# A change to a kernel

A Trainium2 kernel in raw Bass. Each change is traced through the code before it is run; then its result is given, and at the end why.

## The inputs

From the reference program:

~~~python
D_MODEL = 1024
BATCH = 1
SEQ = 256
DEPTH = 1
GRID_W = 64
CTX_LEN = 256
A_HEADS = 8
A_HEAD_DIM = 64
D_A = A_HEADS * A_HEAD_DIM
LORA_W = 64
LORA_A = 64
LORA_G = 128
B_HEADS = 8
B_HEAD_DIM = 64
D_B = B_HEADS * B_HEAD_DIM
WIN_H = 8
WIN_W = 16
N_EXPERTS = 16
N_GROUPS = 4
EXPERTS_PER_GROUP = N_EXPERTS // N_GROUPS
TOP_K = 2
D_EXPERT = 512
RMS_EPS = 1e-6
GN_EPS = 64e-5
IN_SPLITS = (D_A, D_A, D_A, 2 * LORA_W, 2 * LORA_A, LORA_G, D_B, D_B, D_B, D_MODEL, D_MODEL)
IN_COLS = sum(IN_SPLITS)
IN_OFFSETS = tuple(int(o) for o in np.cumsum(IN_SPLITS)[:-1])
DEPTH_2 = 2
HEAD_DIM = 64
Q_BLOCK = 128
MIX_W = 256
N_BRANCH = 4
SB_HEADS = 4
NSA_HEADS = 4
NSA_GATES = 3
CMP_LEN = 32
CMP_STRIDE = 16
SEL_LEN = 64
SEL_TOPK = 16
WINDOW = 512
RET_HEADS = 4
RET_CHUNK = 128
GLA_HEADS = 4
GLA_DK = 32
GLA_DV = 64
GLA_LOWRANK = 16
GLA_TAU = 16.0
GLA_CHUNK = 64
PEER_HEADS = 8
N_KEYS = 128
N_EXPERTS_2 = N_KEYS * N_KEYS
PEER_TOPK = 16
PEER_QDIM = 256
PEER_BLOCK = 128
LN_EPS = 1e-5
def setup_inputs(seed=0):
    out = dict(first_inputs(seed))
    for name, value in second_inputs(seed + 1).items():
        if name != "x":
            out[name + "_2"] = value
    return out
def setup_inputs(seed=0):
    import zlib
    import numpy as np
    out = dict(_drawn_inputs(seed))
    spreads = {}
    factors = {'rw_w_lora_b': 4.612,
     'rw_k_a': 3.291,
     'rw_ln_g': 3.457,
     'rw_ln_b': 5.805,
     'na_q_g': 6.798,
     'na_k_g': 8.0,
     'na_rpb': 3.301,
     'nsa_cmp_pos_2': 5.32,
     'ret_gn_g_2': 26.851,
     'ret_gn_b_2': 25.591,
     'gla_w_alpha_2': 4.84,
     'gla_b_alpha_2': 8.0,
     'gla_norm_g_2': 24.931,
     'nsa_cmp_wk_2': 3.187}
    for name, (base, spread) in spreads.items():
        noise = np.random.default_rng([zlib.crc32(name.encode()), seed]).standard_normal(out[name].shape)
        drawn = base * np.exp(spread * noise) if base else spread * noise
        out[name] = jnp.asarray(drawn.astype(out[name].dtype))
    for name, factor in factors.items():
        out[name] = (out[name] * factor).astype(out[name].dtype)
    return out
~~~

## The kernel

This version passes the check below. Parts that the changes do not touch are left out, as marked.

~~~python
from contextlib import ExitStack
import numpy as np
import concourse.bass as bass
from concourse import mybir
F32 = mybir.dt.float32
F32R = mybir.dt.float32r
U32 = mybir.dt.uint32
I32 = mybir.dt.int32
ALU = mybir.AluOpType
ACT = mybir.ActivationFunctionType
AX = mybir.AxisListType.X
P = 128
D = 1024
KT = D // P
SEQ = 256
CTX = 256
ALL = CTX + SEQ
TT = SEQ // P
TILE = 2048
RING = 6
COLUMNS = (slice(0, TILE // 2), slice(TILE // 2, TILE))
NH = 8
HD = 64
# ... lines 24 to 32 left out
class Stage:
    def __init__(self, nc, name):
        self.nc, self.name, self.sems, self.count = nc, name, {}, {}
    def __getitem__(self, what):
        if what not in self.sems:
            self.sems[what] = self.nc.alloc_semaphore(f"{self.name}_{what}")
# ... lines 39 to 43 left out
    def link(self, eng, ins, what):
        ins.then_inc(self[what], 1)
        self.count[what] += 1
        eng.wait_ge(self[what], self.count[what])
# ... lines 48 to 50 left out
class Core:
    def __init__(self, nc, ctx):
        self.nc, self.ctx = nc, ctx
        self.bank = [ctx.enter_context(nc.psum_tensor(f"bank{i}", [P, 512], F32)) for i in range(8)]
        self.ring = ctx.enter_context(nc.sbuf_tensor("ring", [P, RING, TILE], F32))
    def keep(self, name, shape, dt=F32):
        return self.ctx.enter_context(self.nc.sbuf_tensor(name, shape, dt))
# ... lines 58 to 87 left out
    S = Stage(nc, name)
# ... lines 89 to 95 left out
def product(pe, out, terms):
    for n, (lhsT, rhs) in enumerate(terms):
        ins = pe.matmul(out, lhsT, rhs, start=(n == 0), stop=(n == len(terms) - 1))
    return ins
# ... lines 100 to 111 left out
    S = Stage(C.nc, name)
# ... lines 113 to 122 left out
def linear(C, name, tiles, jobs, kt=KT, extra=None, pairs=(), ahead=(), lead=None, loaded=0, ring=RING, beside=None):
    nc = C.nc
    S = Stage(nc, name)
    by = []
    for j, job in enumerate(jobs):
# ... lines 128 to 140 left out
        _, _, cols, turned, _, _, n, _, _, _ = jobs[j]
# ... lines 142 to 242 left out
def norm(C, name, rows, eps, centred=False, ahead=()):
    nc = C.nc
    S = Stage(nc, name)
    n = rows[0][4]
    with ExitStack() as local:
        work = local.enter_context(nc.sbuf_tensor(name + "_work", [P, KT, n], F32))
        cent = local.enter_context(nc.sbuf_tensor(name + "_cent", [P, KT, n], F32)) if centred else None
        mean = local.enter_context(nc.sbuf_tensor(name + "_mean", [P, n], F32))
        rstd = local.enter_context(nc.sbuf_tensor(name + "_rstd", [P, n], F32))
# ... lines 252 to 309 left out
MOD_REST = 16
# ... lines 311 to 314 left out
    S = Stage(nc, "opening")
    early = 4
    ones = C.sq["ones"]
    both = lambda a, k: a[:, k % 4, :]
    with ExitStack() as local:
        row = local.enter_context(nc.sbuf_tensor("mod_rows", [2, MOD_FIRST * 256], F32))
        rstd = local.enter_context(nc.sbuf_tensor("x_rstd", [P, ALL], F32))
# ... lines 322 to 409 left out
    S = Stage(nc, "heads")
    bank = C.bank
    kk = W["kk"]
    with ExitStack() as local:
        sb = lambda name, shape: local.enter_context(nc.sbuf_tensor(name, shape, F32))
        sq = sb("head_sq", [P, 10, 512])
# ... lines 416 to 498 left out
def delta(C, Z, W, B):
# ... lines 500 to 504 left out
    CC = 2
    bank = C.bank
# ... lines 507 to 521 left out
    V, yT = Z["v"], W["y"]
# ... lines 523 to 535 left out
    with nc.Block() as block:
        @block.tensor
        def _(pe):
# ... lines 539 to 569 left out
            for step in range(STEPS):
# ... lines 571 to 573 left out
                for d in range(2):
# ... lines 575 to 580 left out
                    for q in range(2):
# ... lines 582 to 587 left out
                        for p in range(2 * q, 2 * q + 2):
                            for n, src in enumerate((bb, kn)):
                                for i, c in quads:
# ... lines 591 to 593 left out
                                    if latent:
                                        pe.matmul(out.rearrange("p (a t) -> p a t", a=2), src[half(i), d, p, half(c)],
                                                  query, start=True, stop=True)
# ... lines 597 to 753 left out
        def _(act):
# ... lines 755 to 759 left out
            def gains(n):
                S = stages[n]
                for d in range(2):
# ... lines 763 to 765 left out
                    for p in range(PAIRS):
                        ins = act.activation(W["a"][:, d, p, :], rate_bank(n, d)[:, p * P:(p + 1) * P], ACT.Sigmoid,
                                             bias=C.v["a0"][:, 4 * d + p:4 * d + p + 1])
                    ins.then_inc(S["a"], 1)
            def decays(n):
                S = stages[n]
                for d in range(2):
# ... lines 773 to 775 left out
                    for dst, scale in ((ein, 1.0), (eneg, -1.0)):
                        act.activation(dst[:, d, :, :].rearrange("p a c -> p (a c)"), bank[4 + d][:, :], ACT.Exp,
                                       scale=scale).then_inc(S["decays"], 1)
# ... lines 779 to 781 left out
            for step in range(STEPS):
# ... lines 783 to 812 left out
                for b in range(4):
                    act.wait_ge(S["solved"], b + 1)
                    act.activation(NT[:, 4 * b:4 * b + 4, :], bank[b][:, :].rearrange("p (u t) -> p u t", u=4), ACT.Copy,
                                   scale=-1.0).then_inc(S["nt"], 1)
# ... lines 817 to 828 left out
        def _(dve):
# ... lines 830 to 842 left out
            def operands(n, d):
                S = stages[n]
                parts = lambda a: a.rearrange("p a (c t) -> p a c t", c=CC)
                query, key, grown = parts(qr[:, d, :, 0:P]), parts(W["kk"][:, :, tok(n, d)]), parts(ein[:, d, :, :])
# ... lines 847 to 872 left out
            for step in range(STEPS):
# ... lines 874 to 878 left out
                def tails(d):
                    decay = whole(d).unsqueeze(3).broadcast_to([P, PAIRS, CC, CH])
                    parts = lambda a: a[:, d, :, :].rearrange("p a (c t) -> p a c t", c=CC)
# ... lines 882 to 964 left out
def head_norm(C, name, src, dst, eps, gain, shift, centred, nt=PAIRS, cols=SEQ):
    nc = C.nc
    S = Stage(nc, name)
    half = nt * cols // 512
    with ExitStack() as local:
        work = local.enter_context(nc.sbuf_tensor(name + "_w", [P, nt * cols], F32))
        root = local.enter_context(nc.sbuf_tensor(name + "_r", [P, nt * cols], F32))
        s2 = src[:, :, :].rearrange("p a c -> p (a c)")
        d2 = dst[:, :, :].rearrange("p a c -> p (a c)")
        with nc.Block() as block:
# ... lines 975 to 985 left out
            def _(act):
# ... lines 987 to 991 left out
                for i in range(half):
                    act.wait_ge(S["square_sum"], i + 1)
                    act.activation(root[:, i * 512:(i + 1) * 512], C.bank[4 + i][:, :], ACT.Sqrt, scale=1.0 / HD,
                                   bias=C.eps[eps]).then_inc(S["root"], 1)
# ... lines 996 to 1019 left out
def close(C, A, Z, y, ya, yb, gates, xT, mod):
    nc = C.nc
    S = Stage(nc, "close")
    bank = C.bank
# ... lines 1024 to 1026 left out
    rk, vT, sq = Z["q"], Z["kb"][:, 0:2, :], Z["kb"][:, 2:4, :]
    vT2 = vT.rearrange("p a (b c) -> p (a b) c", b=2)
    with ExitStack() as local:
        sb = lambda name, shape, dt=F32: local.enter_context(nc.sbuf_tensor(name, shape, dt))
        gb = sb("g_lora", [P, NH * HD])
        pick, back, root = sb("y_pick", [P, 12, ROWS1]), sb("y_back", [NH, PAIRS, P]), sb("y_root", [NH, SEQ])
# ... lines 1033 to 1206 left out
def na_attention(C, A, Z, qn, kn, yb):
    nc = C.nc
    S = Stage(nc, "na")
    units = [(h, t) for h in range(NH) for t in range(TT)]
    N = len(units)
    scale = HD ** -0.5
    with ExitStack() as local:
        sb = lambda name, shape: local.enter_context(nc.sbuf_tensor(name, shape, F32))
        bias = sb("na_bias", [P, 3, SEQ])
# ... lines 1216 to 1220 left out
        with nc.Block() as block:
# ... lines 1222 to 1235 left out
            def _(pe):
                def scores(n):
                    h, t = units[n]
                    r, p = slice(HD * (h % 2), HD * (h % 2) + HD), h // 2
                    if n >= 2:
                        pe.wait_ge(S["biased"], n - 1)
                    pe.matmul(C.bank[n % 2][:, :], qn[r, p, t * P:(t + 1) * P], kn[r, p, :],
                              start=True, stop=True).then_inc(S["scores"], 1)
# ... lines 1244 to 1269 left out
            def _(act):
                def exp(n):
                    act.wait_ge(S["max"], n + 1)
                    act.activation(sc[:, n % 3, :], sc[:, n % 3, :], ACT.Exp, bias=mx[:, n:n + 1],
                                   accum_out=rs[:, n:n + 1]).then_inc(S["exp"], 1)
# ... lines 1275 to 1314 left out
def moe(C, A, h2, xT, mod):
    nc = C.nc
    S = Stage(nc, "moe")
# ... lines 1318 to 1338 left out
    with ExitStack() as local:
        sb = lambda name, shape, dt=F32: local.enter_context(nc.sbuf_tensor(name, shape, dt))
# ... lines 1341 to 1374 left out
        sums = lambda s, c: C.bank[4 + 2 * (s % 2) + c]
        with nc.Block() as block:
# ... lines 1377 to 1575 left out
            def _(dve):
# ... lines 1577 to 1611 left out
                spread = lambda a: flat8(a).unsqueeze(2).broadcast_to([P, TT * 4, 4])
# ... lines 1613 to 1691 left out
def first_block(C, A, xT, consts):
    nc = C.nc
    with ExitStack() as outer:
        sb = lambda name, shape: outer.enter_context(nc.sbuf_tensor(name, shape, F32))
# ... lines 1696 to 1705 left out
        with ExitStack() as mid:
# ... lines 1707 to 1711 left out
            with ExitStack() as local:
# ... lines 1713 to 1717 left out
                sums = local.enter_context(nc.sbuf_tensor("mod_sums", [P, 2 * MOD_REST], F32))
# ... lines 1719 to 1721 left out
                def lead_high(S, act):
                    for k in range(KT):
                        for c, gain, q in sides:
                            ins = act.activation(h[0][:, k, c], xn[:, k, c], ACT.Identity, scale=gain[:, k:k + 1],
                                                 bias=mod[:, k:k + 1, q])
# ... lines 1727 to 1758 left out
                        S.link(dve, dve.tensor_tensor(mod[:, a:, 0], sums[:, :], M["bias"][:, a:], ALU.add), "mod")
# ... lines 1760 to 1784 left out
            with ExitStack() as local:
                sl = lambda name, shape: local.enter_context(nc.sbuf_tensor(name, shape, F32))
                W = {"kk": C.ring[:, 5, :].rearrange("p (a c) -> p a c", a=PAIRS),
# ... lines 1788 to 1823 left out
TOPK = 16
PH = 8
KEYS = 128
DN_ALPHA = 4.0 ** 0.25
TILES2 = 29
MIX_AHEAD = 3
# ... lines 1830 to 1832 left out
def mixers(C, A, l_, v2, V, xT, mg, o, spare):
    nc = C.nc
    S = Stage(nc, "mix")
    GATES = 13
    TS = MIX_AHEAD
    JOBS = 2 * TILES2
    STRAIGHT = (2, 5, 8, 11)
    scale = HD ** -0.5
# ... lines 1841 to 1845 left out
    bank = C.bank
# ... lines 1847 to 1850 left out
    with ExitStack() as local:
        sb = lambda name, shape, dt=F32: local.enter_context(nc.sbuf_tensor("x_" + name, shape, dt))
        Z = {n: sb(n, [P, 2, SEQ]) for n in ("sq", "sk", "sv", "rq", "rk", "rv", "rg", "gv", "gr", "nq", "nk", "nvx")}
# ... lines 1854 to 1889 left out
        work = {2: Z["rq"], 3: Z["rk"]}
        root = {2: Z["rv"], 3: Z["gv"]}
# ... lines 1892 to 1909 left out
        with nc.Block() as block:
# ... lines 1911 to 1938 left out
            def _(pe):
# ... lines 1940 to 2081 left out
                def scores(n):
                    t, h = units[n]
                    if n:
                        pe.wait_ge(S["biased"], n)
                    else:
                        pe.wait_ge(S["cmp_pT"], 2)
                        pe.wait_ge(S["doubled"], 32)
                    for b in range(2):
                        ins = pe.matmul(bank[5][:, b * SEQ:(b + 1) * SEQ], Z["nq"][rows(h), h // 2, t * P:(t + 1) * P],
                                        Z["nk"][rows(h), b, :], start=True, stop=True)
                    ins.then_inc(S["scores"], 1)
# ... lines 2093 to 2135 left out
            def _(act):
# ... lines 2137 to 2243 left out
                def exp(n):
                    act.wait_ge(S["max"], n + 1)
                    for b in range(2):
                        part = sc[:, n % 2, b * SEQ:(b + 1) * SEQ]
                        ins = act.activation(part, part, ACT.Exp, bias=mx[:, n, b:b + 1], accum_out=rs[:, n, b:b + 1])
                    ins.then_inc(S["exp"], 1)
# ... lines 2250 to 2284 left out
            def _(dve):
# ... lines 2286 to 2291 left out
                def take(j):
                    n, q = j // 2, j % 2
                    dve.wait_ge(S["job"], j + 1)
# ... lines 2295 to 2306 left out
                def first():
# ... lines 2308 to 2315 left out
                    for q in range(2):
                        for h in (2 * q, 2 * q + 1):
                            dve.wait_ge(S["sums"], h + 1)
                            S.link(dve, dve.tensor_tensor(z[:, h, :], z[:, h, :], bank[3 + h % 2][:, :], ALU.add), "added")
# ... lines 2320 to 2372 left out
                    dve.scalar_tensor_tensor(out=flat(branch[2]), in0=bank[3][:, :], scalar=-1.0 / HD, in1=flat(branch[2]),
                                             op0=ALU.mult, op1=ALU.add).then_inc(S["centred"], 1)
# ... lines 2375 to 2377 left out
                    for n, (i, gain) in enumerate(((3, V["gla_g"]), (2, V["gn_g"]))):
                        dve.wait_ge(S["root"], n + 1)
# ... lines 2380 to 2391 left out
                def second():
# ... lines 2393 to 2409 left out
                    dve.tensor_tensor(pc[:, :, :], pc[:, :, :], wide(cm[:, :]), ALU.subtract).then_inc(S["cmp_s"], 1)
# ... lines 2411 to 2426 left out
                def begin(n):
                    dve.wait_ge(S["scores"], n + 1)
# ... lines 2429 to 2436 left out
                def normalise(n):
                    t, h = units[n]
                    dve.wait_ge(S["exp"], n + 1)
                    L(dve.reciprocal(rs[:, n, :], rs[:, n, :]))
                    L(dve.tensor_tensor(rs[:, n, :], rs[:, n, :], ng[:, t, 3 * h + 1:3 * h + 3], ALU.mult))
                    for b in range(2):
                        part = sc[:, n % 2, b * SEQ:(b + 1) * SEQ]
                        dve.tensor_scalar(part, part, rs[:, n, b:b + 1], None, ALU.mult).then_inc(S["probs"], 1)
# ... lines 2445 to 2468 left out
def merge(C, A, l_, V, xT, mg, o):
    nc = C.nc
    S = Stage(nc, "merge")
    NB = 4
    PAIR = KT // 2
    bank = C.bank
# ... lines 2475 to 2477 left out
    work = mg[:, 0:KT, :]
    mean, rstd = mg[:, KT, :], mg[:, KT + 1, :]
    with ExitStack() as local:
        sb = lambda name, shape: local.enter_context(nc.sbuf_tensor(name, shape, F32R))
        mh = sb("merged_halves", [P, 2, KT, SEQ])
        w2 = sb("merge_weights", [P, 4, 2, TILE // 2])
        with nc.Block() as block:
            @block.sync
            def _(sp):
                for n in range(BRANCH_AHEAD, NB):
                    sp.dma_start(branch_tile(C, n), A["w_branch"][l_ * 4 + n, :, :]).then_inc(S[f"loaded{n}"], 16)
                for n in range(NB, 2 * NB):
                    if n >= RING:
                        sp.wait_ge(S["pair"], PAIR * (n - RING + 1))
                    sp.dma_start(branch_tile(C, n), A["w_out2"][l_ * 4 + n - NB, :, :]).then_inc(S[f"loaded{n}"], 16)
                sp.wait_ge(S["low"], 2 * NB)
                for n in range(WQ_AHEAD):
                    sp.dma_start(query_tile(C, n), A["peer_wq"][l_ * 8 + n, :, :]).then_inc(S["ahead"], 16)
                sp.wait_ge(S["ahead"], 16 * WQ_AHEAD)
            @block.tensor
            def _(pe):
                for i in range(NB):
                    for b in range(PAIR):
                        if i:
                            pe.wait_ge(S["gated"], PAIR * (i - 1) + b + 1)
                        if i >= BRANCH_AHEAD:
                            pe.wait_ge(S[f"loaded{i}"], 16)
# ... lines 2505 to 2509 left out
                def column_sum(m):
                    pe.wait_ge(S["x"], m + 1)
                    ins = pe.matmul(bank[4][:, 0:SEQ], C.sq["ones"], xT[:, m, :], start=(m == 0), stop=(m == KT - 1))
                    return ins
                for m in range(KT):
# ... lines 2515 to 2525 left out
                    ins.then_inc(S["job"], 1)
                    if m:
                        column_sum(m - 1)
                column_sum(KT - 1).then_inc(S["sum"], 1)
                for k in range(KT):
                    if k % 2 == 0:
                        pe.wait_ge(S["squares"], k // 2 + 1)
                    ins = pe.matmul(bank[5][:, 0:SEQ], C.sq["ones"], work[:, k, :], start=(k == 0), stop=(k == KT - 1))
                ins.then_inc(S["square_sum"], 1)
            @block.scalar
            def _(act):
                def high(p):
                    n = NB + p // 2
                    if p % 2 == 0:
                        act.wait_ge(S[f"loaded{n}"], 16)
                    if p >= 4:
                        act.wait_ge(S["job"], p - 3)
                    act.activation(w2[:, p % 4, 0, :], branch_tile(C, n)[:, COLUMNS[p % 2]], ACT.Copy).then_inc(S["high"], 1)
# ... lines 2544 to 2550 left out
                act.wait_ge(S["sum"], 1)
                act.activation(mean, bank[4][:, 0:SEQ], ACT.Copy, scale=1.0 / D).then_inc(S["mean"], 1)
                for b in range(PAIR):
                    act.wait_ge(S["centred"], b + 1)
                    act.activation(two(work, 2 * b), two(xT, 2 * b), ACT.Square).then_inc(S["squares"], 1)
                act.wait_ge(S["square_sum"], 1)
                act.activation(rstd, bank[5][:, 0:SEQ], ACT.Sqrt, scale=1.0 / D, bias=C.eps[2]).then_inc(S["root"], 1)
                for k in range(KT):
                    act.wait_ge(S["scaled"], k + 1)
# ... lines 2560 to 2562 left out
            def _(dve):
                def low(p):
                    dve.wait_ge(S["high"], p + 1)
                    dve.tensor_tensor(w2[:, p % 4, 1, :], branch_tile(C, NB + p // 2)[:, COLUMNS[p % 2]],
                                      w2[:, p % 4, 0, :].bitcast(F32), ALU.subtract).then_inc(S["low"], 1)
# ... lines 2568 to 2570 left out
                def total(i, b):
                    dve.wait_ge(S["gated"], PAIR * i + b + 1)
                    if i > 1:
                        dve.wait_ge(S["added"], PAIR * (i - 2) + b + 1)
                    dve.tensor_tensor(gate(i, b), gate(i, b), gate(i - 1, b), ALU.add)\
                       .then_inc(S["merged" if i == 3 else "added"], 1)
                def merged_low(b):
                    dve.wait_ge(S["merged_high"], b + 1)
                    dve.tensor_tensor(two(mh[:, 1, :, :], 2 * b), merged(b), two(mh[:, 0, :, :], 2 * b).bitcast(F32),
                                      ALU.subtract).then_inc(S["merged_low"], 1)
# ... lines 2581 to 2596 left out
                for m in range(KT):
                    if m + 4 < KT:
                        low(m + 4)
                    dve.wait_ge(S["job"], m + 1)
                    dve.scalar_tensor_tensor(out=xT[:, m, :], in0=xT[:, m, :], scalar=DN_ALPHA, in1=bank[m % 4][:, 0:SEQ],
                                             op0=ALU.mult, op1=ALU.add).then_inc(S["x"], 1)
                dve.wait_ge(S["mean"], 1)
                for b in range(PAIR):
                    x = xT[:, 2 * b:2 * b + 2, :]
                    dve.tensor_tensor(x, x, mean.unsqueeze(1).broadcast_to([P, 2, SEQ]), ALU.subtract)\
                       .then_inc(S["centred"], 1)
                dve.wait_ge(S["root"], 1)
                S.link(dve, dve.reciprocal(rstd, rstd), "inverse")
                for k in range(KT):
                    dve.wait_ge(S["squares"], k // 2 + 1)
                    dve.scalar_tensor_tensor(out=xT[:, k, :], in0=xT[:, k, :], scalar=V["ln1_g"][:, k:k + 1], in1=rstd,
                                             op0=ALU.mult, op1=ALU.mult).then_inc(S["scaled"], 1)
        S.close()
WQ_SLOT = 3
WQ_AHEAD = 3
def query_tile(C, n):
    return C.ring[:, WQ_SLOT + n % WQ_AHEAD, :]
def peer(C, A, l_, x1, spare, V):
    nc = C.nc
    S = Stage(nc, "peer")
    U = TT * PH
# ... lines 2623 to 2650 stand in the diff
        diag = sb("peer_diag", [P, 2, GK, P])
        top = sb("peer_top", [P, 2, TOPK])
        ti = sb("peer_ti", [P, 2, TOPK], U32)
        tf = sb("peer_tf", [P, 2, TOPK])
        cand = sb("peer_cand", [P, TOPK * TOPK])
        spot = sb("peer_spot", [P, TOPK * TOPK])
        bi = sb("peer_bi", [P, TOPK], U32)
        part = sb("peer_part", [P, 2, TOPK], U32)
        pf = sb("peer_pf", [P, 2, TOPK])
        iota = sb("peer_iota", [P, TOPK])
        gate = sb("peer_gate", [P, U, TOPK])
        chosen = sb("peer_chosen", [P, TOPK])
        den = sb("peer_den", [P, U])
        inv = sb("peer_inv", [P, U])
        index = sb("peer_index", [P, U, TOPK], U32)
        acts = sb("peer_act", [P, 2, TOPK])
        gel = sb("peer_gelu", [P, 2, GK])
# ... lines 2668 to 2673 stand in the diff
            return max([i for i in range(j) if place[i] == place[j]], default=None)
        def row(j):
            return places[place[j]]
        def landed(eng, j):
            eng.wait_ge(S[f"row{place[j]}"], 16 * use[j])
        qbank = lambda j: C.bank[2 + j % 2][:, 0:SEQ]
        sbank = lambda h: C.bank[4 + h % 2]
        with nc.Block() as block:
# ... lines 2682 to 2690 stand in the diff
                sp.wait_ge(S["ahead"], 16 * MIX_AHEAD)
            @block.gpsimd
            def _(pool):
                pool.iota(iota[:, :], pattern=[[1, TOPK]], base=0, channel_multiplier=0,
                          allow_small_or_imprecise_dtypes=True).then_inc(S["iota"], 1)
                for j in range(ROWS):
# ... lines 2697 to 2702 stand in the diff
                        pool.wait_ge(S["sums"], earlier(j) + 1)
                    pool.indirect_dma_start(
                        out=row(j), out_offset=None, in_=A["peer_uv"],
                        in_offset=bass.IndirectOffsetOnAxis(ap=index[:, g, k:k + 1], axis=0))\
                        .then_inc(S[f"row{place[j]}"], 16)
            @block.tensor
            def _(pe):
                def job(j):
# ... lines 2711 to 2723 stand in the diff
                        for q in range(2):
                            ins = pe.matmul(sbank(h)[:, (2 * t + q) * P:(2 * t + q + 1) * P],
                                            qv[:, 2 * h + q, t * P:(t + 1) * P], keys[:, 2 * h + q, :],
                                            start=True, stop=True)
                    ins.then_inc(S["scores"], 1)
                def turn_rows(t):
                    if t:
                        pe.wait_ge(S["x_out"], 2)
                    for k in range(KT):
# ... lines 2733 to 2739 stand in the diff
                        turn_rows(j // 2)
                        scores(j // 2)
                    if j in (6, 8):
                        scores(j // 2 - 1)
# ... lines 2744 to 2765 stand in the diff
                    for i in range(size):
                        j = j0 + i
                        for c in range(2):
                            ins = pe.matmul(C.bank[2 * t + c][:, :], diag[:, q % 2, i, :],
# ... lines 2770 to 2790 stand in the diff
                    act.wait_ge(S["scores"], h + 1)
                    act.activation(s[:, :, :].rearrange("p (t a) c -> p t a c", t=TT)[:, :, 2 * h:2 * h + 2, :],
                                   sbank(h)[:, :].rearrange("p (t a c) -> p t a c", t=TT, a=2), ACT.Copy)\
                       .then_inc(S["scores_out"], 1)
                def exp(g):
# ... lines 2796 to 2807 stand in the diff
                    act.wait_ge(S["x_turned"], t + 1)
# ... lines 2809 to 2839 stand in the diff
                    act.activation(gel[:, q % 2, 0:size], acts[:, g % 2, c:c + size], ACT.Gelu).then_inc(S["gelu"], 1)
                    act.wait_ge(S["weights"], q + 1)
                    if q >= 2:
                        act.wait_ge(S["sums"], groups[q - 1][2])
                    for n in range(size):
# ... lines 2845 to 2871 stand in the diff
                def step(ins):
                    ins.then_inc(S["search"], 1)
                    count[0] += 1
                def settle():
                    dve.wait_ge(S["search"], count[0])
                def search(g, piece):
                    a, b = slice(0, 8), slice(8, 16)
                    square = [P, TOPK, TOPK]
                    c3 = cand[:, :].rearrange("p (a b) -> p a b", a=TOPK)
                    w3 = spot[:, :].rearrange("p (a b) -> p a b", a=TOPK)
                    two = [s[:, 2 * g + q, :] for q in range(2)]
                    if piece == 0:
                        dve.wait_ge(S["scores_out"], g % PH + 1)
# ... lines 2885 to 2903 left out
                    if piece == 2:
# ... lines 2905 to 2913 left out
                        step(dve.tensor_scalar(gate[:, g, :], chosen[:, :], chosen[:, 0:1], None, ALU.subtract))
                        settle()
                    if piece == 3:
                        step(dve.tensor_scalar(part[:, 0, :], bi[:, :], 4, None, ALU.logical_shift_right))
                        step(dve.tensor_scalar(part[:, 1, :], bi[:, :], 15, None, ALU.bitwise_and))
                        settle()
                        step(dve.tensor_copy(pf[:, :, :], part[:, :, :]))
                        settle()
                        for q, w in ((0, c3), (1, w3)):
                            step(dve.tensor_tensor(w, pf[:, q, :].unsqueeze(2).broadcast_to(square),
                                                   iota[:, :].unsqueeze(1).broadcast_to(square), ALU.is_equal))
                        settle()
                        for q, w in ((0, c3), (1, w3)):
                            step(dve.tensor_tensor(w, w, tf[:, q, :].unsqueeze(1).broadcast_to(square), ALU.mult))
                        settle()
                        for q, w in ((0, c3), (1, w3)):
                            step(dve.tensor_reduce(pf[:, q, :], w, AX, ALU.add))
                        settle()
                        step(dve.scalar_tensor_tensor(out=pf[:, 0, :], in0=pf[:, 0, :], scalar=float(KEYS),
# ... lines 2933 to 2965 stand in the diff
                    if i == 0:
                        dve.wait_ge(S["exp"], g + 1)
                        dve.reciprocal(inv[:, g:g + 1], den[:, g:g + 1]).then_inc(S["inverse"], 1)
                    for j in range(j0, j0 + size):
                        landed(dve, j)
                        u = row(j)[:, 0:D]
                        dve.tensor_tensor_reduce(u, u, xtok[:, t, :], 1.0, 0.0, ALU.mult, ALU.add,
                                                 acts[:, g % 2, j % TOPK:j % TOPK + 1]).then_inc(S["dots"], 1)
                    if g + 2 < U:
                        search(g + 2, i)
                    dve.wait_ge(S["inverse"], g + 1)
                    dve.wait_ge(S["gelu"], q + 1)
                    c = j0 % TOPK
                    dve.scalar_tensor_tensor(out=wts[:, q % 2, 0:size], in0=gel[:, q % 2, 0:size], scalar=inv[:, g:g + 1],
# ... lines 2980 to 2993 stand in the diff
    with ExitStack() as outer:
        so = lambda name, shape: outer.enter_context(nc.sbuf_tensor(name, shape, F32))
        v2 = so("vec2", [P, VEC2_COLS])
        spare = so("spare", [P, KT, SEQ])
        V = {name: v2[:, at:at + n] for name, (at, n) in VEC2_AT.items()}
        with ExitStack() as mid:
# ... lines 3000 to 3002 left out
            mixers(C, A, l_, v2, V, xT, mg, o, spare)
            merge(C, A, l_, V, xT, mg, o)
        peer(C, A, l_, xT, spare, V)
def second_block(C, A, xT):
    norm(C, "ln_in", [(xT[:, :, :], xT[:, :, :], C.v["lnin_g"], C.v["lnin_b"], SEQ)], 2, centred=True,
         ahead=[(C.ring[:, n, :], A["w_in2"][n, :, :]) for n in range(MIX_AHEAD)])
    with C.nc.Fori(0, 2) as l_:
        layer(C, A, l_, xT)
VEC2 = [("gn_g", 2), ("gn_b", 2), ("gla_g", 2), ("ln1_g", 8), ("ln1_b", 8), ("ln2_g", 8), ("ln2_b", 8), ("offset", 1)]
# ... lines 3012 to 3017 left out
        C = Core(nc, ctx)
        square = C.keep("square", [P, len(SQUARE), P])
        C.sq = {k: square[:, i, :] for i, k in enumerate(SQUARE)}
        epst = C.keep("eps", [P, len(EPS)])
        C.eps = [epst[:, i:i + 1] for i in range(len(EPS))]
        C.masks = C.keep("masks", [P, 5, CH])
        vec = C.keep("vec", [P, VEC_COLS])
        C.v = {}
# ... lines 3026 to 3032 left out
        S = Stage(nc, "end")
# ... lines 3034 to 3065 left out
def lay_out(I):
    f = {k: np.asarray(v) for k, v in I.items()}
    A = {}
# ... lines 3069 to 3133 left out
    cols = lambda a, n: w[:, :, a:a + n]
# ... lines 3135 to 3163 left out
    arrays, A = {}, {}
    for name, a in lay_out(inputs).items():
        arrays[f"in_{name}"] = a
        A[name] = nc.dram_tensor(f"in_{name}", a.shape, mybir.dt.from_np(a.dtype), kind="ExternalInput").ap()
# ... lines 3168 to 3172 left out
~~~

## The check

Each version is built for the chip and then run in the instruction-level simulator with its race detector on. The run must end, and the outputs must be finite and agree with the reference within bounds. A version can fail by a data race, a semaphore race, a deadlock, NaN or inf, wrong values, a read of memory that it has not written, or a refusal by the build. The simulator fills memory that was never written with NaN and refuses most reads of bytes that still belong to an earlier tile.

## Change 1, to the kernel above

~~~diff
--- before.py
+++ after.py
@@ -2623,28 +2623,28 @@
     ROWS = U * TOPK
     NS = 13
     FEWER = 3 * (NS - 2)
-    FIRST = 10
+    FIRST = 9
     GK = 4
     PARTS = TOPK // GK
     groups = []
     for g in range(U):
         j = g * TOPK
-        for i, n in enumerate((4, 4, 4, 4) if g + 1 < U else (4, 4, 4, 2, 1, 1)):
+        for i, n in enumerate((4, 4, 4, 4) if g + 1 < U else (4, 4, 2, 2, 2, 1, 1)):
             groups.append((g, i, j, n))
             j += n
     NG = len(groups)
     JOBS = 2 * PH
     offset = V["offset"]
-    TS = WQ_AHEAD
     flat = lambda n: C.ring[:, n, :]
     s = C.ring[:, 0:2, :].rearrange("p a (u c) -> p (a u) c", c=KEYS)
     xtok = flat(2).rearrange("p (t c) -> p t c", t=TT)
     y = flat(3).rearrange("p (t c) -> p t c", t=TT)
-    work = y[:, 0, :].rearrange("p (k t) -> p k t", k=KT)
     with ExitStack() as local:
         sb = lambda name, shape, dt=F32: local.enter_context(nc.sbuf_tensor(name, shape, dt))
-        mean = sb("peer_mean", [P, P])
-        rstd = sb("peer_rstd", [P, P])
+        total = sb("peer_total", [P, TT, 2])
+        mean = sb("peer_mean", [P, TT])
+        spread = sb("peer_spread", [P, TT])
+        shift = sb("peer_shift", [P, TT])
         uv = sb("uv_rows", [P, NS - 3, 2 * D])
         qv = sb("peer_q", [P, 2 * PH, SEQ])
         keys = sb("peer_keys", [P, 2 * PH, KEYS])
@@ -2668,6 +2668,8 @@
         wts = sb("peer_wts", [P, 2, GK])
         places = [flat(4), flat(5)] + [uv[:, n, :] for n in range(NS - 3)] + \
                  [spare[:, :, :].rearrange("p k t -> p (k t)")]
+        query = {n: query_tile(C, n) for n in range(PH)}
+        query[3], query[4] = places[NS - 2], places[NS - 1]
         place = [2 + j % (NS - 2) if j < FEWER else (j - FEWER) % NS for j in range(ROWS)]
         use = [place[:j + 1].count(place[j]) for j in range(ROWS)]
         def earlier(j):
@@ -2682,9 +2684,10 @@
             @block.sync
             def _(sp):
                 sp.dma_start(keys[:, :, :], A["peer_keys"][l_, :, :, :]).then_inc(S["keys"], 16)
-                for n in range(TS, JOBS // 2):
-                    sp.wait_ge(S["job"], 2 * (n - TS) + 2)
-                    sp.dma_start(query_tile(C, n), A["peer_wq"][l_ * 8 + n, :, :]).then_inc(S[f"loaded{n % TS}"], 16)
+                for n in (3, 4, 6, 7, 5):
+                    if n >= 5:
+                        sp.wait_ge(S["job"], 2 * (n % WQ_AHEAD) + 2)
+                    sp.dma_start(query[n], A["peer_wq"][l_ * 8 + n, :, :]).then_inc(S[f"loaded{n}"], 16)
                 sp.wait_ge(S["dots"], ROWS)
                 for n in range(MIX_AHEAD):
                     sp.dma_start(C.ring[:, n, :], A["w_in2"][l_ * TILES2 + TILES2 + n, :, :]).then_inc(S["ahead"], 16)
@@ -2697,6 +2700,8 @@
                     g, k = j // TOPK, j % TOPK
                     if k == 0:
                         pool.wait_ge(S["found"], g + 1)
+                    if j in (NS - 4, NS - 3):
+                        pool.wait_ge(S["job"], 8 if j == NS - 4 else 10)
                     if j == FEWER:
                         pool.wait_ge(S["job"], JOBS)
                     if earlier(j) is not None:
@@ -2711,13 +2716,14 @@
                     n = j // 2
                     if j >= 2:
                         pe.wait_ge(S["q_out"], j - 1)
-                    if n >= TS:
-                        pe.wait_ge(S[f"loaded{n % TS}"], 16 * (n // TS))
-                    w = query_tile(C, n)[:, COLUMNS[j % 2]]
+                    if n >= WQ_AHEAD:
+                        pe.wait_ge(S[f"loaded{n}"], 16)
+                    w = query[n][:, COLUMNS[j % 2]]
                     product(pe, qbank(j), [(w[:, k * P:(k + 1) * P], x1[:, k, :]) for k in range(KT)])\
                         .then_inc(S["job"], 1)
                 def scores(h):
                     pe.wait_ge(S["q_out"], 2 * h + 2)
+                    pe.wait_ge(S["keys"], 16)
                     if h >= 2:
                         pe.wait_ge(S["scores_out"], h - 1)
                     for t in range(TT):
@@ -2733,7 +2739,6 @@
                         ins = pe.transpose(C.bank[6 + k // 4][:, (k % 4) * P:(k % 4) * P + P],
                                            x1[:, k, t * P:(t + 1) * P], C.sq["ident"])
                     ins.then_inc(S["x_turned"], 1)
-                pe.wait_ge(S["keys"], 16)
                 for j in range(FIRST):
                     job(j)
                     if j in (1, 3):
@@ -2744,22 +2749,11 @@
                 def turn_back(t):
                     for k in range(KT):
                         if k % 4 == 0:
-                            pe.wait_ge(S["y"], 2 * t + k // 4 + 1)
-                        ins = pe.transpose(C.bank[4 + k // 2][:, (k % 2) * SEQ + t * P:(k % 2) * SEQ + (t + 1) * P],
+                            pe.wait_ge(S["normed"], 2 * t + k // 4 + 1)
+                        ins = pe.transpose(C.bank[4 + 2 * t + k // 4][:, (k % 4) * P:(k % 4) * P + P],
                                            y[:, t, k * P:(k + 1) * P], C.sq["ident"])
-                        if k % 2:
+                        if k % 4 == 3:
                             ins.then_inc(S["y_turned"], 1)
-                def column_sum(t):
-                    pe.wait_ge(S["x"], 4 * (t + 1))
-                    product(pe, C.bank[4][:, 0:P], [(C.sq["ones"], x1[:, k, t * P:(t + 1) * P]) for k in range(KT)])\
-                        .then_inc(S["sum"], 1)
-                def square_sum(t):
-                    for k in range(KT):
-                        if k % 4 == 0:
-                            pe.wait_ge(S["squares"], 2 * t + k // 4 + 1)
-                        ins = pe.matmul(C.bank[5][:, 0:P], C.sq["ones"], work[:, k, :], start=(k == 0),
-                                        stop=(k == KT - 1))
-                    ins.then_inc(S["square_sum"], 1)
                 for q, (g, i, j0, size) in enumerate(groups):
                     t = g // PH
                     pe.wait_ge(S["diag"], q + 1)
@@ -2770,21 +2764,13 @@
                                             row(j)[:, D + c * 512:D + (c + 1) * 512],
                                             start=(j % (PH * TOPK) == 0), stop=(j % (PH * TOPK) == PH * TOPK - 1))
                         ins.then_inc(S["sums"], 1)
-                    if q == 0:
-                        scores(4)
+                    if q in (1, 3, 5, 7):
+                        scores(4 + q // 2)
                     if FIRST + q < JOBS:
                         job(FIRST + q)
-                    if q in (2, 4, 6):
-                        scores(4 + q // 2)
-                    if q == PH * PARTS + 2:
+                    if q == PH * PARTS + 14:
                         turn_back(0)
-                    if q == PH * PARTS + 8:
-                        column_sum(0)
-                    if q == PH * PARTS + 16:
-                        square_sum(0)
                 turn_back(1)
-                column_sum(1)
-                square_sum(1)
             @block.scalar
             def _(act):
                 def scores_out(h):
@@ -2796,12 +2782,7 @@
                     act.wait_ge(S["found"], g + 1)
                     act.activation(gate[:, g, :], gate[:, g, :], ACT.Exp, accum_out=den[:, g:g + 1])\
                        .then_inc(S["exp"], 1)
-                def y_out(t):
-                    act.wait_ge(S["sums"], (t + 1) * PH * TOPK)
-                    for c in range(2):
-                        act.activation(y[:, t, c * 512:(c + 1) * 512], C.bank[2 * t + c][:, :], ACT.Copy)\
-                           .then_inc(S["y"], 1)
-                def query(j):
+                def query_out(j):
                     act.wait_ge(S["job"], j + 1)
                     act.activation(qv[:, j, :], qbank(j), ACT.Copy).then_inc(S["q_out"], 1)
                 def rows_out(t):
@@ -2809,31 +2790,32 @@
                     for i in range(2):
                         act.activation(xtok[:, t, i * 512:(i + 1) * 512], C.bank[6 + i][:, :], ACT.Copy)\
                            .then_inc(S["x_out"], 1)
-                for j in range(FIRST):
-                    query(j)
+                def totals(t):
+                    for c in range(2):
+                        act.wait_ge(S["combined"], 2 * t + c + 1)
+                        part = y[:, t, c * 512:(c + 1) * 512]
+                        act.activation(part, part, ACT.Copy, accum_out=total[:, t, c:c + 1]).then_inc(S["total"], 1)
+                def squares(t):
+                    act.wait_ge(S["mean"], t + 1)
+                    act.activation(xtok[:, t, :], y[:, t, :], ACT.Square, bias=mean[:, t:t + 1],
+                                   accum_out=spread[:, t:t + 1]).then_inc(S["squares"], 1)
+                def root(t):
+                    act.wait_ge(S["squares"], t + 1)
+                    act.activation(spread[:, t:t + 1], spread[:, t:t + 1], ACT.Sqrt, scale=1.0 / D, bias=C.eps[2])\
+                       .then_inc(S["root"], 1)
+                def out(k, t):
+                    act.wait_ge(S["y_turned"], 2 * t + k // 4 + 1)
+                    act.activation(x1[:, k, t * P:(t + 1) * P], C.bank[4 + 2 * t + k // 4][:, (k % 4) * P:(k % 4) * P + P],
+                                   ACT.Identity, scale=V["ln2_g"][:, k:k + 1], bias=V["ln2_b"][:, k:k + 1])\
+                       .then_inc(S["out"], 1)
+                for j in range(FIRST - 1):
+                    query_out(j)
                     if j in (1, 3):
                         rows_out(j // 2)
                         scores_out(j // 2)
-                    if j in (6, 8):
-                        scores_out(j // 2 - 1)
-                def mean_out(t):
-                    act.wait_ge(S["sum"], t + 1)
-                    act.activation(mean[:, :], C.bank[4][:, 0:P], ACT.Copy, scale=1.0 / D).then_inc(S["mean"], 1)
-                def squares(t):
-                    for c in range(2):
-                        act.wait_ge(S["centred"], 2 * t + c + 1)
-                        act.activation(work[:, 4 * c:4 * c + 4, :], x1[:, 4 * c:4 * c + 4, t * P:(t + 1) * P], ACT.Square)\
-                           .then_inc(S["squares"], 1)
-                def root(t):
-                    act.wait_ge(S["square_sum"], t + 1)
-                    act.activation(rstd[:, :], C.bank[5][:, 0:P], ACT.Sqrt, scale=1.0 / D, bias=C.eps[2])\
-                       .then_inc(S["root"], 1)
-                def shift(t):
-                    for k in range(KT):
-                        act.wait_ge(S["scaled"], t * KT + k + 1)
-                        x = x1[:, k, t * P:(t + 1) * P]
-                        act.activation(x, x, ACT.Identity, bias=V["ln2_b"][:, k:k + 1]).then_inc(S["out"], 1)
-                exp(0)
+                    if j == 6:
+                        scores_out(2)
+                        exp(0)
                 for q, (g, i, j0, size) in enumerate(groups):
                     act.wait_ge(S["dots"], j0 + size)
                     c = j0 % TOPK
@@ -2845,27 +2827,31 @@
                         ins = act.activation(diag[:, q % 2, n, :], C.sq["ident"], ACT.Copy,
                                              scale=wts[:, q % 2, n:n + 1])
                     ins.then_inc(S["diag"], 1)
-                    if q and FIRST + q - 1 < JOBS:
-                        query(FIRST + q - 1)
-                    if q in (1, 3, 5, 7):
-                        scores_out(4 + q // 2)
+                    if FIRST - 1 + q < JOBS:
+                        query_out(FIRST - 1 + q)
+                    if q in (0, 2, 4, 6, 8):
+                        scores_out(3 + q // 2)
                     if i == PARTS - 1 and g + 1 < U:
                         exp(g + 1)
-                    if q == PH * PARTS + 1:
-                        y_out(0)
-                    if q == PH * PARTS + 10:
-                        mean_out(0)
-                    if q == PH * PARTS + 14:
+                    if q == PH * PARTS + 6:
+                        totals(0)
+                    if q == PH * PARTS + 9:
                         squares(0)
-                    if q == PH * PARTS + 18:
                         root(0)
-                    if q == PH * PARTS + 22:
-                        shift(0)
-                y_out(1)
-                mean_out(1)
+                    if q == PH * PARTS + 16:
+                        for k in range(0, KT, 2):
+                            out(k, 0)
+                act.activation(total[:, 0, 0:1], total[:, 0, 0:1], ACT.Sqrt, scale=0.0, bias=C.eps[3])\
+                   .then_inc(S["table"], 1)
+                totals(1)
                 squares(1)
                 root(1)
-                shift(1)
+                act.wait_ge(S["inverse_root"], 2)
+                act.wait_ge(S["shift"], 2)
+                act.activation(y[:, 1, 512:D], y[:, 1, 512:D], ACT.Identity, scale=spread[:, 1:2], bias=shift[:, 1:2])\
+                   .then_inc(S["normed"], 1)
+                for k in range(0, KT, 2):
+                    out(k, 1)
             @block.vector
             def _(dve):
                 count = [0]
@@ -2933,33 +2919,34 @@
                                                       in1=pf[:, 1, :], op0=ALU.mult, op1=ALU.add))
                         settle()
                         dve.tensor_scalar(index[:, g, :], pf[:, 0, :], offset, None, ALU.add).then_inc(S["found"], 1)
-                def update(t):
-                    for i in range(4):
-                        dve.wait_ge(S["y_turned"], 4 * t + i + 1)
-                        c = (slice(None), slice(2 * i, 2 * i + 2), slice(t * P, (t + 1) * P))
-                        dve.scalar_tensor_tensor(out=x1[c], in0=x1[c], scalar=DN_ALPHA,
-                                                 in1=C.bank[4 + i][:, :].rearrange("p (a c) -> p a c", a=2)
-                                                 [:, :, t * P:(t + 1) * P],
-                                                 op0=ALU.mult, op1=ALU.add).then_inc(S["x"], 1)
                 dve.wait_ge(S["iota"], 1)
                 for g in range(2):
                     for piece in range(PARTS):
                         search(g, piece)
+                def combine(t):
+                    dve.wait_ge(S["sums"], (t + 1) * PH * TOPK)
+                    for c in range(2):
+                        cols = slice(c * 512, (c + 1) * 512)
+                        dve.scalar_tensor_tensor(out=y[:, t, cols], in0=xtok[:, t, cols], scalar=DN_ALPHA,
+                                                 in1=C.bank[2 * t + c][:, :], op0=ALU.mult, op1=ALU.add)\
+                           .then_inc(S["combined"], 1)
                 def centre(t):
-                    dve.wait_ge(S["mean"], t + 1)
-                    for c in range(2):
-                        x = x1[:, 4 * c:4 * c + 4, t * P:(t + 1) * P]
-                        dve.tensor_tensor(x, x, mean[:, :].unsqueeze(1).broadcast_to([P, 4, P]), ALU.subtract)\
-                           .then_inc(S["centred"], 1)
-                def scaled(t):
+                    dve.wait_ge(S["total"], 2 * t + 2)
+                    S.link(dve, dve.tensor_tensor(mean[:, t:t + 1], total[:, t, 0:1], total[:, t, 1:2], ALU.add), "added")
+                    dve.tensor_scalar(mean[:, t:t + 1], mean[:, t:t + 1], -1.0 / D, None, ALU.mult).then_inc(S["mean"], 1)
+                def scaled(t, parts):
                     dve.wait_ge(S["root"], t + 1)
-                    S.link(dve, dve.reciprocal(rstd[:, :], rstd[:, :]), "inverse_root")
-                    dve.wait_ge(S["centred"], 2 * t + 2)
-                    dve.wait_ge(S["squares"], 2 * t + 2)
-                    for k in range(KT):
-                        x = x1[:, k, t * P:(t + 1) * P]
-                        dve.scalar_tensor_tensor(out=x, in0=x, scalar=V["ln2_g"][:, k:k + 1], in1=rstd[:, :],
-                                                 op0=ALU.mult, op1=ALU.mult).then_inc(S["scaled"], 1)
+                    S.link(dve, dve.reciprocal(spread[:, t:t + 1], spread[:, t:t + 1]), "inverse_root")
+                    S.link(dve, dve.tensor_tensor(shift[:, t:t + 1], mean[:, t:t + 1], spread[:, t:t + 1], ALU.mult), "shift")
+                    for c in range(parts):
+                        part = y[:, t, c * 512:(c + 1) * 512]
+                        dve.tensor_scalar(part, part, spread[:, t:t + 1], shift[:, t:t + 1], ALU.mult, ALU.add)\
+                           .then_inc(S["normed"], 1)
+                def out(k, t):
+                    dve.wait_ge(S["y_turned"], 2 * t + k // 4 + 1)
+                    dve.tensor_scalar(x1[:, k, t * P:(t + 1) * P], C.bank[4 + 2 * t + k // 4][:, (k % 4) * P:(k % 4) * P + P],
+                                      V["ln2_g"][:, k:k + 1], V["ln2_b"][:, k:k + 1], ALU.mult, ALU.add)\
+                       .then_inc(S["out"], 1)
                 dve.wait_ge(S["x_out"], 4)
                 for q, (g, i, j0, size) in enumerate(groups):
                     t = g // PH
@@ -2980,14 +2967,19 @@
                                              in1=gate[:, g, c:c + size], op0=ALU.mult, op1=ALU.mult)\
                        .then_inc(S["weights"], 1)
                     if q == PH * PARTS + 5:
-                        update(0)
+                        combine(0)
+                    if q == PH * PARTS + 8:
+                        centre(0)
                     if q == PH * PARTS + 12:
-                        centre(0)
-                    if q == PH * PARTS + 20:
-                        scaled(0)
-                update(1)
+                        scaled(0, 2)
+                    if q == PH * PARTS + 16:
+                        for k in range(1, KT, 2):
+                            out(k, 0)
+                combine(1)
                 centre(1)
-                scaled(1)
+                scaled(1, 1)
+                for k in range(1, KT, 2):
+                    out(k, 1)
         S.close()
 def layer(C, A, l_, xT):
     nc = C.nc
~~~

### Trace

1. Hunks in order.
   - FIRST goes from 10 to 9. The last unit's groups become (4,4,2,2,2,1,1). TS and `work` are dropped.
   - `mean`/`rstd` of [P,P] become small `total`, `mean`, `spread`, `shift`.
   - `query` maps tiles 3 and 4 to `places[11]` and `places[12]`.
   - SP loads tiles 3, 4, 6, 7, 5 on `loaded3..7`.
   - Pool waits on `job` at j = 9 and 10.
   - PE takes weights from `query[n]`, the `keys` wait moves into `scores`, and scores(4..7) come at q = 1,3,5,7. `turn_back` uses banks 4+2t+k//4, and the column and square sums go.
   - ACT gets new places for `query_out`/`scores_out`, then `totals`, `squares`, `root`, `out` and one `normed`.
   - DVE gets `combine`, `centre`, `scaled`, `out`.

2. Groups: 4+4+2+2+2+1+1 = 16, so NG = 60 + 7 = 67 and every row is covered once. The greatest size stays 4 = GK. The i values 4..6 occur only for g = 15, where neither `search(g+2, i)` nor `exp(g+1)` runs.

3. Tile loads. `query_tile` is `C.ring[:, 3 + n % 3, :]`, so tiles 0,1,2 sit in ring 3,4,5. Tile 6 goes to ring 3 after job >= 2 (jobs 0,1), tile 7 to ring 4 after job >= 4, tile 5 to ring 5 after job >= 6. Each replaced tile has been read. Tiles 3 and 4 go to uv[9] and spare, both [P,2048] F32. PE waits `loaded{n}` at 16 for each, and each name has one DMA.

4. Can a gather overwrite tile 3 or 4? place[9] = 11 waits job 8 (jobs 6,7 done); place[10] = 12 waits job 10 (jobs 8,9 done). Rows 11..32 wait for sums of earlier rows, and row 33 waits job 16 before ring 4 and 5. Closed by these waits.

5. Does job 10 deadlock against the gathers? job(9) runs at PE q=0, after sums of rows 0..3, which Pool issued before row 10. Job 16 comes at q=6, after row 27; Pool can issue up to row 32 without it. No cycle.

6. Queries and scores. PE before the loop runs jobs 0..8 and scores 0..3. ACT runs query_out 0..7 and scores_out 0..2, then in the loop query_out(8+q).
   - First trip: scores(3) needs q_out 8, given by query_out(7).
   - q=1: scores(4) needs q_out 10, and ACT q=1 gives query_out(9) since job(9) came at PE q=0.
   - q=7: scores(7) needs 16; job(15) came at q=6 and query_out(15) follows diag 7.
   - scores_out(3..7) at q=0,2,4,6,8 follow scores 3..7, issued before the loop and at q=1,3,5,7.
   - DVE search(3,0) at q=4 needs scores_out 4, given at ACT q=0; search(7,0) at q=20 needs 8, given at q=8.
   - exp(0) now precedes query_out(7). `found` 1 needs only scores_out 1 and Pool's `iota`, so that also closes.

7. `keys` wait: it now precedes each matmul that reads `keys`. Closed.

8. The tail of t=0. combine(0) is at q=37 on DVE with sums >= 128, reached at q=31; `totals(0)` is at ACT q=38, centre(0) at DVE q=40, squares(0) at ACT q=41, scaled(0,2) at DVE q=44, turn_back(0) at PE q=46, outs at q=48. Each waits for a step placed earlier, so no cycle. `y` is ring 3, last read as tile 6 by job(13), before those sums; PE matmuls complete in order.

9. Who else uses the bytes of `xtok`? `xtok = flat(2)`, that is `C.ring[:, 2, :]`. Its old last reader was `tensor_tensor_reduce(u, u, xtok[:, t, :] ...)` with `.then_inc(S["dots"], 1)`. SP relies on this: `sp.wait_ge(S["dots"], ROWS)`, then `for n in range(MIX_AHEAD): sp.dma_start(C.ring[:, n, :], A["w_in2"]...)`. MIX_AHEAD = 3, so n = 2 writes ring 2, both halves of `xtok`. Is there a new reader after dots 256? Yes: `combine(1)` has `in0=xtok[:, t, cols]` for t=1, behind `dve.wait_ge(S["sums"], 256)`. The last sums follow the last dots through gelu, weights, diag and matmul. SP's wait opens before that, and nothing joins the DMA of n=2 to combine(1). The DMA and the read touch columns 1024..2047 of ring slot 2 unordered.

10. It goes further: `squares(1)` writes `xtok[:, t, :]` for t=1 on ACT, unordered against the same DMA, over the weights prefetched for the next layer. ACT waits `mean` 2, never `ahead`. squares(0) and combine(0) run before the last dots and are ordered for that half. For t=1 the race exists on every run.

11. Bank use in `out`. At q=48 ACT takes k = 0,2,4,6 and DVE k = 1,3,5,7. For t=0, k=0 and k=1 both read bank 4, all partitions, each behind only `y_turned` >= 1. The Trainium skill's PSUM page says two engines reading one bank and quadrant at once collide, reads included. Nothing orders the two engines here. Whether the simulator flags read with read is not printed.

12. `normed` for t=1. DVE `scaled(1, 1)` increments once for columns 0:512 and ACT once for 512:D, both after `shift` 2 at the earliest. PE's `pe.wait_ge(S["normed"], 3)` for k=0 may be met by ACT's increment while DVE's half is unfinished. That is a wait two increments can meet, but it lies after combine(1).

13. Remaining places. `C.eps[3]` depends on EPS, which is left out. Space shrinks: two 512-byte tiles go, a few small ones come. `accum_out` on Copy and Square is legal for ScalarE. `table` overwrites total[:,0,0:1], read by centre(0) before later dots that ACT awaited.

14. Ranking. The xtok access of combine(1) against SP's prefetch into ring slot 2 is unordered on every schedule, and precedes the ambiguous `normed` wait. The shared-bank reads at q=48 come earlier and belong to the same class. No deadlock or build fault shows in the printed lines. The forecast is a data race.

Verdict before the run: it fails with a data race (chance of passing: 4 in 100).

### Result

The version failed with a data race.

~~~text
PsumBankConflict: PSUM bank conflict (core 0): Activation READ(bank4) and the earlier DVE READ(bank4) both use PSUM bank 4, partitions 0-31, and nothing orders them: the earlier instruction is DVE instruction #2277 and engine Activation is only synchronized with DVE instructions through #2275.
Prior Instruction I-20176 : DVE TensorScalarPtr wait:S[peer_y_turned]>=1 out=[dt.float32@xT_set+768:[[2048, 128], [1, 128]]] in=[dt.float32@bank4_set+384:[[512, 128], [1, 128]], dt.float32@vec2_set+25:[[39, 128], [1, 1]], dt.float32@vec2_set+33:[[39, 128], [1, 1]]] op0=AluOpType.mult reverse0=False op1=AluOpType.add reverse1=False apply_transpose=False is_tensor_scalar_addr=False is_scalar_tensor_tensor=False is_tensor_tensor_scan=False negate_second_output=False  update:S[peer_out]++1
Current Instruction I-18772 : ACT Activation wait:S[peer_y_turned]>=1 out=[dt.float32@xT_set:[[2048, 128], [1, 128]]] in=[dt.float32@bank4_set:[[512, 128], [1, 128]], dt.float32@vec2_set+30:[[39, 128], [1, 1]], dt.float32@vec2_set+22:[[39, 128], [1, 1]], 0] func=ActivationFunctionType.Identity  update:S[peer_out]++1
~~~

## Trying a fix

Step 11 found it: DVE instruction #2277 reads `bank4_set+384` (k=3), Activation reads `bank4_set` (k=0). Splitting `out` by bank cures both t. Steps 9, 10 and 12 name the same slip elsewhere: ring slot 2 needs `squares` 2; `turn_back` must count both `normed` increments.

~~~diff
--- before.py
+++ after.py
@@ -2691,4 +2691,6 @@
                 sp.wait_ge(S["dots"], ROWS)
                 for n in range(MIX_AHEAD):
+                    if n == 2:
+                        sp.wait_ge(S["squares"], 2)
                     sp.dma_start(C.ring[:, n, :], A["w_in2"][l_ * TILES2 + TILES2 + n, :, :]).then_inc(S["ahead"], 16)
                 sp.wait_ge(S["ahead"], 16 * MIX_AHEAD)
@@ -2749,6 +2751,6 @@
                 def turn_back(t):
                     for k in range(KT):
-                        if k % 4 == 0:
-                            pe.wait_ge(S["normed"], 2 * t + k // 4 + 1)
+                        if k == 0:
+                            pe.wait_ge(S["normed"], 2 * t + 2)
                         ins = pe.transpose(C.bank[4 + 2 * t + k // 4][:, (k % 4) * P:(k % 4) * P + P],
                                            y[:, t, k * P:(k + 1) * P], C.sq["ident"])
@@ -2840,5 +2842,5 @@
                         root(0)
                     if q == PH * PARTS + 16:
-                        for k in range(0, KT, 2):
+                        for k in range(KT // 2):
                             out(k, 0)
                 act.activation(total[:, 0, 0:1], total[:, 0, 0:1], ACT.Sqrt, scale=0.0, bias=C.eps[3])\
@@ -2851,5 +2853,5 @@
                 act.activation(y[:, 1, 512:D], y[:, 1, 512:D], ACT.Identity, scale=spread[:, 1:2], bias=shift[:, 1:2])\
                    .then_inc(S["normed"], 1)
-                for k in range(0, KT, 2):
+                for k in range(KT // 2):
                     out(k, 1)
             @block.vector
@@ -2974,10 +2976,10 @@
                         scaled(0, 2)
                     if q == PH * PARTS + 16:
-                        for k in range(1, KT, 2):
+                        for k in range(KT // 2, KT):
                             out(k, 0)
                 combine(1)
                 centre(1)
                 scaled(1, 1)
-                for k in range(1, KT, 2):
+                for k in range(KT // 2, KT):
                     out(k, 1)
         S.close()
~~~

ACT reads only banks 4 and 6 and DVE only banks 5 and 7 in `out`. The third prefetch follows `squares(1)`, which follows `combine(1)`. PE counts both halves of `normed` before its first transpose; DVE and ACT make them without waiting for PE's transposes, so no cycle arises. No memory or semaphore is added. What remains is `C.eps[3]`, whose table is left out, and an unseen bound or ordering; neither weighs much. Chance of passing: 86 in 100.

The patched version passed the check.

The run confirms that the patched version passes; it was not run on a chip. The patch cures the reported conflict. Steps 9, 10 and 12 concern unordered SBUF accesses, the last through an ambiguous count, and not a bank shared in PSUM. The text before the run says that DVE and ACT make `normed` without waiting for PE's transposes; this holds only for the transposes of the same t. The increments for t=1 come after `out(k, 0)`, which waits for `turn_back(0)`. PE issues `turn_back(0)` earlier, so there is still no cycle. The `squares` and `normed` hunks follow from the code, but no run tested them alone, so neither is proven needed for the check. It gives up the alternation by k within a bank. PE's transposes of columns 0:512 now also wait for 512:D, and the ring slot 2 prefetch waits for `squares(1)`.

## Why change 1 failed

The message gives the deciding rule: two engines' uses of one PSUM bank and partitions must be ordered. Before the change only DVE, in `update(t)`, evacuated the transposes that `turn_back` wrote. ACT read bank 4 in `mean_out` only behind `sum`, whose matmuls waited for `x`, DVE's own completion count.

A chip is exposed too: the Trainium skill's PSUM page measured ScalarE-read with VectorE-read on one bank and quadrant, disjoint columns included, raising `PSUM_COLLISION` and mostly returning wrong data when the accesses overlap in time. Both engines are released by the same `y_turned` count. This kernel's own overlap is not run.

The trace in hindsight. The forecast of a data race was right. Step 11 holds the reported cause, but step 14 rested the forecast on step 9's `xtok` race and left step 11 behind it, although step 14 itself noted that the q=48 reads come earlier. The message settles step 11's doubt "Whether the simulator flags read with read": it does.

The faults of steps 9, 10 and 12 follow from the code, but no run shows any of them failing by itself; the patched version orders both. Step 13 left `C.eps[3]` open because EPS is left out. The patched version keeps that line and passes.

To carry over. When a change splits PSUM evacuation between ScalarE and VectorE, compute the bank and the partitions of each index for both engines. Where both use one bank in the same 32-partition quadrant, order them or give each its own bank. Waiting for the same producer semaphore does not order two reads with each other, and reads of disjoint columns can still collide when they overlap in time.
